# A change to a kernel

A Trainium2 kernel in raw Bass. Each change is traced through the code before it is run; then its result is given, and at the end why.

## The inputs

From the reference program:

~~~python
D_MODEL = 1024
BATCH = 1
SEQ = 256
DEPTH = 1
MEM_LEN = 256
MOBA_HEADS = D_MODEL // 128
MOBA_HEAD_DIM = 64
MOBA_WIDTH = MOBA_HEADS * MOBA_HEAD_DIM
MOBA_BLOCK = 256
MOBA_TOPK = 3
MOBA_Q_CHUNK = 32
GLA_HEADS = 4
GLA_VAL_DIM = (D_MODEL // 2) // GLA_HEADS
GLA_KEY_DIM = GLA_VAL_DIM // 2
GLA_K_WIDTH = GLA_HEADS * GLA_KEY_DIM
GLA_V_WIDTH = GLA_HEADS * GLA_VAL_DIM
GLA_GATE_RANK = 16
GLA_GATE_TEMP = 16.0
GLA_CHUNK = 64
MIX_WIDTH = MOBA_WIDTH + GLA_V_WIDTH
IN_SPLITS = (MOBA_WIDTH, MOBA_WIDTH, MOBA_WIDTH, GLA_K_WIDTH, GLA_K_WIDTH, GLA_V_WIDTH, GLA_V_WIDTH, GLA_GATE_RANK)
IN_WIDTH = 3 * MOBA_WIDTH + 2 * GLA_K_WIDTH + 2 * GLA_V_WIDTH + GLA_GATE_RANK
XATTN_HEADS = 4
XATTN_HEAD_DIM = D_MODEL // XATTN_HEADS
D_FF = 4 * D_MODEL
LN_EPS = 1e-5
RMS_EPS = 1e-6
DEEPNORM_ALPHA = (2.0 * DEPTH) ** 0.25
DEEPNORM_BETA = (8.0 * DEPTH) ** -0.25
kernel_name = "hymba_moba_gla_deepnorm_layer"
_drawn_inputs = setup_inputs
def setup_inputs(seed: int = 0) -> dict:
    key = jax.random.key(seed)
    ks = jax.random.split(key, 32)
    f32 = jnp.float32
    def nrm(k, shape, fan_in, gain=1.0):
        return jax.random.normal(k, shape, f32) * (gain * fan_in ** -0.5)
    L = DEPTH
    b = DEEPNORM_BETA
    in_gains = (1.0, 1.0, b, 1.0, 1.0, b, 1.0, 1.0)
    pieces = [nrm(ks[10 + i], (L, D_MODEL, w), D_MODEL, g) for i, (w, g) in enumerate(zip(IN_SPLITS, in_gains))]
    w_in = jnp.concatenate(pieces, axis=-1)
    xkv = jnp.concatenate([nrm(ks[20], (L, D_MODEL, D_MODEL), D_MODEL), nrm(ks[21], (L, D_MODEL, D_MODEL), D_MODEL, b)], axis=-1)
    return {
        "x": jax.random.normal(ks[0], (BATCH, SEQ, D_MODEL), f32),
        "mem": jax.random.normal(ks[1], (BATCH, MEM_LEN, D_MODEL), f32),
        "w_in": w_in,
        "w_gate_up": nrm(ks[2], (L, GLA_GATE_RANK, GLA_K_WIDTH), GLA_GATE_RANK),
        "b_gate": 0.1 * jax.random.normal(ks[3], (L, GLA_K_WIDTH), f32),
        "gla_norm_g": 1.0 + 0.02 * jax.random.normal(ks[4], (L, GLA_VAL_DIM), f32),
        "w_mix_o": nrm(ks[5], (L, MIX_WIDTH, D_MODEL), MIX_WIDTH, b),
        "ln1_g": 1.0 + 0.02 * jax.random.normal(ks[6], (L, D_MODEL), f32),
        "ln1_b": 0.02 * jax.random.normal(ks[7], (L, D_MODEL), f32),
        "w_xq": nrm(ks[8], (L, D_MODEL, D_MODEL), D_MODEL),
        "w_xkv": xkv,
        "w_xo": nrm(ks[9], (L, D_MODEL, D_MODEL), D_MODEL, b),
        "ln2_g": 1.0 + 0.02 * jax.random.normal(ks[22], (L, D_MODEL), f32),
        "ln2_b": 0.02 * jax.random.normal(ks[23], (L, D_MODEL), f32),
        "w_ff1": nrm(ks[24], (L, D_MODEL, D_FF), D_MODEL, b),
        "w_ff2": nrm(ks[25], (L, D_FF, D_MODEL), D_FF, b),
        "ln3_g": 1.0 + 0.02 * jax.random.normal(ks[26], (L, D_MODEL), f32),
        "ln3_b": 0.02 * jax.random.normal(ks[27], (L, D_MODEL), f32),
    }
def setup_inputs(seed=0):
    import zlib
    import numpy as np
    out = dict(_drawn_inputs(seed))
    spreads = {}
    factors = {'w_gate_up': 2.839,
     'b_gate': 7.089,
     'gla_norm_g': 25.296,
     'ln1_g': 2.716,
     'ln1_b': 2.861,
     'ln2_g': 7.664,
     'ln2_b': 7.863,
     'ln3_g': 7.821,
     'ln3_b': 8.73}
    for name, (base, spread) in spreads.items():
        noise = np.random.default_rng([zlib.crc32(name.encode()), seed]).standard_normal(out[name].shape)
        drawn = base * np.exp(spread * noise) if base else spread * noise
        out[name] = __import__('jax').numpy.asarray(drawn.astype(out[name].dtype))
    for name, factor in factors.items():
        out[name] = (out[name] * factor).astype(out[name].dtype)
    return out
~~~

## The kernel

This version passes the check below. Parts that the changes do not touch are left out, as marked.

~~~python
from contextlib import ExitStack
import numpy as np
import concourse.bass as bass
from concourse import mybir
D = 1024
S = 256
P = 128
HA, DA = 8, 64
HG, DK, DV = 4, 64, 128
CHUNK = 64
RANK = 16
HX, DX = 4, 256
F = 4 * D
GATE_TEMP = 16.0
LN_EPS, RMS_EPS = 1e-5, 1e-6
ALPHA = 2.0 ** 0.25
QA, KA, VA, QG, KG, VG, RG, GL = 0, 512, 1024, 1536, 1792, 2048, 2560, 3072
LEVELS = [64, 32, 16, 8, 4, 2, 1]
SLOPES = [2.0 ** (-8.0 * (h + 1) / HA) for h in range(HA)]
MASKED = -1e36
C_ID, C_DIST, C_MASK = 0, P, P + 3 * P
N_CONST = C_MASK + len(LEVELS) * P
WARM_UP = [512, 512, 128]
G = 8
def shape_constants():
    c = np.zeros((P, N_CONST), np.float32)
    c[:, C_ID:C_ID + P] = np.eye(P)
    q, k = np.arange(P)[:, None], np.arange(S)[None, :]
    c[:, C_DIST:C_DIST + P] = np.where(k[:, :P] <= q, k[:, :P] - q, MASKED)
    c[:, C_DIST + P:C_DIST + 3 * P] = np.where(k <= q + P, k - q - P, MASKED)
    s, t = np.arange(P)[:, None], np.arange(P)[None, :]
    for n, w in enumerate(LEVELS):
        own = (s // (2 * w) == t // (2 * w)) & (s % (2 * w) < w) & (t % (2 * w) >= w)
        c[:, C_MASK + n * P:C_MASK + (n + 1) * P] = own
    return c
CHUNKS = [
    ("w_in", "cols", QG), ("w_in", "cols", QA), ("w_in", "cols", KA), ("w_in", "cols", VA),
    ("w_in", "cols", VG), ("w_in", "cols", RG),
    ("w_xkv", "cols", 0), ("w_xkv", "cols", 512), ("w_xkv", "cols", 1024),
    ("w_mix_o", "rows", 0), ("w_mix_o", "rows", 512),
    ("w_xkv", "cols", 1536),
    ("w_xq", "cols", 0), ("w_xq", "cols", 512),
# ... lines 43 to 70 left out
FRONT_FILLS = (
    [("qg0", 0), ("qg1", 1), ("kg0", 2), ("kg1", 3), ("glr", 4), ("qa0", 5), ("qa1", 6), ("qa2", 7), ("qa3", 4), ("z", 0),
     ("ka0", 1), ("ka1", 2), ("ka2", 3), ("ka3", 0), ("va0", 2)]
    + [(f"score{h}", b) for h, b in enumerate((4, 5, 6, 7, 1, 3, 0, 2))] + [("va1", 4), ("vg0", 5), ("vg1", 1)]
# ... lines 75 to 87 left out
FILL = {}
for _name, _bank in FRONT_FILLS:
    FILL[_name] = (_bank, sum(b == _bank for b, _ in FILL.values()))
# ... lines 91 to 93 left out
FF_BASE = [sum(b == bank for b, _ in FILL.values()) for bank in range(8)]
def build(nc, x, lead, memT, w_in, w_glr, w_gate_up, b_gate, gla_norm_g, w_mix_o, ln1_g, ln1_b, w_xq, w_xkv,
# ... lines 96 to 101 left out
    with ctx:
        def sb(name, shape, dt=f32):
            return ctx.enter_context(nc.sbuf_tensor(name, shape, dt))
        def sem(name):
            return ctx.enter_context(nc.semaphore(name))
        raw = sb("raw", [P, RAW, 2048])
        w_hi = sb("w_hi", [P, 2, 2, 2048], f32r)
        w_lo = sb("w_lo", [P, 2, 2, 2048], f32r)
        actA = sb("actA", [P, 2, 8, S], f32r)
        actA_hi, actA_lo = actA[:, 0], actA[:, 1]
        actB = sb("actB", [P, 2, 8, S], f32r)
        actB_hi, actB_lo = actB[:, 0], actB[:, 1]
        X = sb("X", [P, 2, D])
        wglr = sb("wglr", [P, 8, RANK])
        wgu = sb("wgu", [6 * RANK, 256])
        wgu_split = sb("wgu_split", [6 * RANK, 256], f32r)
        glrT = sb("glrT", [6 * RANK, S], f32r)
        bgate = sb("bgate", [P, 2])
        headsel = sb("headsel", [P, 2])
        gnorm = sb("gnorm", [P, DV])
        negmax = sb("negmax", [P, 2 * HA])
        sums = sb("sums", [P, 2 * HA])
        rsums = sb("rsums", [P, 2 * HA])
        diag = sb("diag", [P, 8])
        ssq = sb("ssq", [P, 8])
# ... lines 127 to 133 stand in the diff
        cmax = sb("cmax", [P, 2 * HX])
        cneg = sb("cneg", [P, 2 * HX])
        csum = sb("csum", [P, 2 * HX])
        crec = sb("crec", [P, 2 * HX])
        with ExitStack() as first:
            const = first.enter_context(nc.sbuf_tensor("const", [P, N_CONST], f32))
            probs = first.enter_context(nc.sbuf_tensor("probs", [P, HA * 384], f32))
            probsT = first.enter_context(nc.sbuf_tensor("probsT", [P, HA * 384], f32))
            qk = first.enter_context(nc.sbuf_tensor("qk", [P, 2048], f32))
            values = first.enter_context(nc.sbuf_tensor("values", [P, 2048], f32))
            gla = first.enter_context(nc.sbuf_tensor("gla", [P, 2560], f32))
            att = first.enter_context(nc.sbuf_tensor("att", [P, 1536], f32))
            reset = first.enter_context(nc.sbuf_tensor("reset", [P, 512], f32))
            qkdiag = first.enter_context(nc.sbuf_tensor("qkdiag", [P, 512], f32))
        again = sb("again", [P, N_CONST + 2 * HA * 384 + 2048 + 2048 + 2560 + 1536 + 512 + 512], f32r)
        at = dict(const=0, probs=N_CONST)
        at["probsT"] = at["probs"] + HA * 384
        at["qk"] = at["probsT"] + HA * 384
        at["values"] = at["qk"] + 2048
        at["gla"] = at["values"] + 2048
        at["att"] = at["gla"] + 2560
        at["reset"] = at["att"] + 1536
        at["qkdiag"] = at["reset"] + 512
        def shared(name, a, b):
            return again[:, at[name] + a:at[name] + b]
# ... lines 159 to 176 left out
        lnb = probsT[:, 2048:3072]
# ... lines 178 to 196 left out
        bank = [ctx.enter_context(nc.psum_tensor(f"bank{b}", [P, 512], f32)) for b in range(8)]
        bank_full = [sem(f"bank_full{b}") for b in range(8)]
        bank_free = [sem(f"bank_free{b}") for b in range(8)]
        raw_in = [sem(f"raw_in{r}") for r in range(RAW)]
        hi_done = sem("hi_done")
        lo_done = sem("lo_done")
        early_in = [sem(f"early_in{n}") for n in range(len(EARLY_LOADS))]
        wglr_zeroed, wglr_hi, wglr_lo = map(sem, ("wglr_zeroed", "wglr_hi", "wglr_lo"))
        wgu_hi, wgu_lo, glr_hi = map(sem, ("wgu_hi", "wgu_lo", "glr_hi"))
        early_hi, early_lo, first_x_hi = sem("early_hi"), sem("early_lo"), sem("first_x_hi")
        pool_lo = sem("pool_lo")
        rows_used = sem("rows_used")
        wglr_in, wgu_in, const_in, masks_in = map(sem, ("wglr_in", "wgu_in", "const_in", "masks_in"))
# ... lines 210 to 215 stand in the diff
        lev_q_zeroed = sem("lev_q_zeroed")
        bias_done, score_done, exp_done, prob_done = map(sem, ("bias_done", "score_done", "exp_done", "prob_done"))
        mix_hi = sem("mix_hi")
        right_done = sem("right_done")
        cright_done, cq_lo_done = sem("cright_done"), sem("cq_lo_done")
        expr_done, gate_done = sem("expr_done"), sem("gate_done")
        expo_done, decay_done, lev_done, qkdiag_done = map(sem, ("expo_done", "decay_done", "lev_done", "qkdiag_done"))
        ssq_done, meansq_done, rms_done, glao_done = map(sem, ("ssq_done", "meansq_done", "rms_done", "glao_done"))
        var_done, rstd_done, ln_done = map(sem, ("var_done", "rstd_done", "ln_done"))
        seeded = sem("seeded")
        yT_lo = sem("yT_lo")
        xT_hi = sem("xT_hi")
        cneg_done, cexp_done, cprob_done = map(sem, ("cneg_done", "cexp_done", "cprob_done"))
        mem_hi, mem_lo, mem_sum = sem("mem_hi"), sem("mem_lo"), sem("mem_sum")
        cq_hi_done, cT_hi_done = sem("cq_hi_done"), sem("cT_hi_done")
        cross_hi = sem("cross_hi")
        small_done, sq_done, hid_hi, hid_lo = map(sem, ("small_done", "sq_done", "hid_hi", "hid_lo"))
# ... lines 233 to 236 left out
        def freed(name):
            return bank_free[FILL[name][0]]
        def wait_out(eng, name):
            b, before = FILL[name]
            eng.wait_ge(bank_free[b], before + 1)
# ... lines 242 to 255 left out
        block_order = list(block_home)
# ... lines 257 to 266 left out
        def _(sp):
            def chunk_source(c, half):
                name, kind, at = CHUNKS[c]
                w = weights[name]
                if kind == "cols":
                    return w[half * 512:(half + 1) * 512, at:at + 512].rearrange("(a p) n -> p a n", p=P)
                return w[at + half * 256:at + (half + 1) * 256, :].rearrange("(a p) n -> p a n", p=P)
            def load(u, src, tiles):
                if u >= RAW:
                    wait_lo(sp, u - RAW)
                sp.dma_start(half_view(u).rearrange("p (a n) -> p a n", a=tiles), src).then_inc(raw_in[u % RAW], 16)
            def load_chunk(c):
                for half in range(2):
                    load(unit(c, half), chunk_source(c, half), 4 if CHUNKS[c][1] == "cols" else 2)
            def load_ln(n):
                g, b = ln_rows[n]
                sp.dma_start(lng, g.partition_broadcast(P)).then_inc(ln_in[n], 16)
                sp.dma_start(lnb, b.partition_broadcast(P)).then_inc(ln_in[n], 16)
            for n, (k0, k1) in enumerate(EARLY_LOADS):
                sp.dma_start(early_raw[:, k0:k1, :].rearrange("p k n -> p (k n)"),
                             lead[:, k0 * EARLY_ROW:k1 * EARLY_ROW]).then_inc(early_in[n], 16)
                if n == WGLR_BEHIND:
                    sp.dma_start(wglr[:].rearrange("p a n -> p (a n)"), w_glr).then_inc(wglr_in, 16)
            load_chunk(1)
            load_chunk(2)
            sp.dma_start(const[:, 0:C_MASK], consts[:, 0:C_MASK]).then_inc(const_in, 16)
            for c in range(3, 6):
                load_chunk(c)
            sp.dma_start(const[:, C_MASK:N_CONST], consts[:, C_MASK:N_CONST]).then_inc(masks_in, 16)
            load(MEM_UNIT, memT.rearrange("(a p) s -> p a s", p=P), 8)
            load_chunk(6)
            sp.dma_start(X[:], x.rearrange("(t p) n -> p t n", p=P)).then_inc(x_in, 16)
# ... lines 299 to 302 left out
            sp.wait_ge(bank_full[FILL["pv1"][0]], FILL["pv1"][1] + 1)
# ... lines 304 to 307 left out
            def load_ff1(u, g):
                sp.dma_start(raw[:, u % RAW, :].rearrange("p (a n) -> p a n", a=4),
                             ff1_src[u % 2][:, :, bass.ds(g * 512, 512)]).then_inc(raw_in[u % RAW], 16)
            def load_ff2(u, g):
                sp.dma_start(raw[:, u % RAW, :].rearrange("p (a n) -> p a n", a=2),
                             w_ff2[bass.ds(g * 512 + (u % 2) * 256, 256), :].rearrange("(a p) n -> p a n", p=P))\
                    .then_inc(raw_in[u % RAW], 16)
            for c, source, g in ((C_FF1_0, load_ff1, 0), (C_FF1_1, load_ff1, 1), (C_FF2_0, load_ff2, 0)):
                for half in range(2):
                    u = unit(c, half)
                    wait_lo(sp, u - RAW)
                    source(u, g)
                if c == C_FF1_0:
                    sp.wait_ge(ln_done, 4)
                    load_ln(1)
            u0 = unit(C_LOOP, 0)
            with sp.Fori(0, G // 2 - 1) as i:
                for n in range(4):
                    for half in range(2):
                        k = 2 * n + half
                        sp.wait_ge(lo_done, i * 8 + lo_count(u0 + k - RAW))
                        if n % 2 == 0:
                            load_ff1(u0 + k, i * 2 + 2 + n // 2)
                        else:
                            load_ff2(u0 + k, i * 2 + 1 + n // 2)
            for half in range(2):
                u = unit(C_LAST, half)
                wait_lo(sp, u - RAW)
                load_ff2(u, G - 1)
            sp.wait_ge(ln_done, 8)
            load_ln(2)
            for t in range(2):
                for n in range(2):
                    sp.wait_ge(ln_done, 8 + 2 * t + n + 1)
                    cols = slice(n * 512, (n + 1) * 512)
                    sp.dma_start(out[t * P:(t + 1) * P, cols], X[:, t, cols]).then_inc(out_done, 16)
            sp.wait_ge(out_done, 64)
        @block.gpsimd
        def _(pool):
            pool.memset(reset[:], 1.0).then_inc(pool_link, 1)
            pool.memset(minus_half[:], -0.5).then_inc(half_done, 1)
            pool.wait_ge(pool_link, 1)
            pool.memset(reset[:, :].rearrange("p (c s) -> p c s", s=CHUNK)[:, :, 0:1], 0.0).then_inc(reset_done, 1)
            pool.memset(headsel[:], 0.0).then_inc(pool_link, 1)
            pool.wait_ge(pool_link, 2)
            pool.memset(headsel[0:64, 0:1], 1.0).then_inc(headsel_done, 1)
            pool.wait_ge(headsel_done, 1)
            pool.memset(headsel[64:128, 1:2], 1.0).then_inc(headsel_done, 1)
            pool.wait_ge(headsel_done, 2)
            pool.memset(wglr_split.bitcast(f32), 0.0).then_inc(wglr_zeroed, 1)
            pool.wait_ge(const_in, 16)
            for h in range(HA):
# ... lines 360 to 370 left out
            for n in range(len(LEVELS) + 1):
                w = LEVELS[n] if n < len(LEVELS) else P
                def part(v, c):
# ... lines 374 to 382 left out
                pool.tensor_tensor(part(lev[n % 2], 0), part(kgT, 0), part(expo[n % 2], 0), ALU.mult).then_inc(lev_done, 1)
                if n == len(LEVELS):
                    pool.tensor_tensor(part(lev[n % 2], 1), part(qgT, 1), part(expo[n % 2], 1), ALU.mult)\
                        .then_inc(lev_done, 1)
                else:
                    for r in range(2):
                        own = slice(64 * r, 64 * r + 64)
# ... lines 390 to 400 left out
            def lo_half(u, half):
                cut = slice(half * 1024, (half + 1) * 1024)
                pool.wait_ge(hi_done, hi_count(u))
                pool.tensor_tensor(w_lo[:, 0, 1, cut], half_view(u)[:, cut], w_hi[:, 0, 1, cut].bitcast(f32),
# ... lines 405 to 410 left out
            for n in range(3):
                if n == 1:
                    pool.wait_ge(ln_done, 4)
                    for half in range(2):
                        lo_half(unit(12, 1), half)
                    lo_half(unit(C_FF1_0, 1), 0)
                for t in range(2):
                    pool.wait_ge(var_done, 2 * n + t + 1)
                    pool.tensor_tensor(rstd[:, n, t, :], vareps[:, n, t, :], minus_half[:, 0:1], ALU.pow)\
                        .then_inc(rstd_done, 1)
                    if n == 1 and t == 0:
                        lo_half(unit(C_FF1_0, 1), 1)
                    if n == 1 and t == 0:
                        wait_out(pool, "yt01")
                        pool.wait_ge(xT_hi, 6)
                        sl = (slice(None), slice(4, 8), slice(0, P))
                        pool.tensor_tensor(actA_lo[sl], yT_half, actA_hi[sl].bitcast(f32), ALU.subtract)\
                            .then_inc(yT_lo, 1)
        @block.scalar
        def _(act):
            def hi(u, dst, chunk=None):
                act.wait_ge(raw_in[u % RAW], raw_count(u))
                if chunk is not None and chunk >= 2:
                    before = chunk - 2
                    if before in ROWS_END:
                        act.wait_ge(rows_used, ROWS_END[before])
                    elif before in CHUNK_END:
                        wait_full(act, CHUNK_END[before])
                    else:
                        act.wait_ge(bank_full[3], FF_BASE[3] + 1)
                act.copy(dst, half_view(u)).then_inc(hi_done, 1)
            def hi_half(c, half):
                hi(unit(c, half), w_hi[:, c % 2, half, :], c)
            def evacuate(name, dst, scale=None):
                b = wait_full(act, name)
                if scale is None:
                    return act.copy(dst, b[:, :]).then_inc(freed(name), 1)
                return act.mul(dst, b[:, :], scale).then_inc(freed(name), 1)
            def right(name):
                b = wait_full(act, name)
                dst, scale = block_home[name]
                if scale is None:
                    act.copy(dst, b[:, S:2 * S]).then_inc(right_done, 1)
                else:
                    act.mul(dst, b[:, S:2 * S], scale).then_inc(right_done, 1)
            act.wait_ge(half_done, 1)
            act.copy(diag[:], minus_half[:])
            for n, k0, k1, a, b in EARLY_CUTS[1:]:
                act.wait_ge(early_in[n], 16)
                act.copy(early_part(actA_hi, w_hi, k0, k1, a, b), early_raw[:, k0:k1, a:b]).then_inc(early_hi, 1)
# ... lines 461 to 480 left out
            act.activation(zabs, zabs, ACT.Exp, scale=-1.0).then_inc(act_link, 1)
# ... lines 482 to 489 left out
            def exps(h):
                for t, (a, b) in enumerate(((0, P), (P, 3 * P))):
# ... lines 492 to 496 left out
                    act.activation(v, v, ACT.Exp, bias=negmax[:, 2 * h + t:2 * h + t + 1], scale=-1.0,
# ... lines 498 to 521 left out
            def exp_r(t):
                b = wait_full(act, f"rg{t}")
                act.activation(sg[:, t, :], b[:, :], ACT.Exp, scale=-1.0).then_inc(expr_done, 1)
# ... lines 525 to 540 left out
            def seed(bank_at, t, c):
                act.mul(bank_at[:, :], X[:, t, c * 512:(c + 1) * 512], ALPHA).then_inc(seeded, 1)
            def decay(n):
                act.wait_ge(expo_done, n + 1)
                act.activation(expo[n % 2], expo[n % 2], ACT.Exp, scale=1.0 / GATE_TEMP).then_inc(decay_done, 1)
# ... lines 546 to 628 left out
            def cexps(h):
                act.wait_ge(cneg_done, h + 1)
                b = wait_full(act, f"cs{h}")
                for t in range(2):
                    i = act.activation(cprobs[:, h, t, :], b[:, t * S:(t + 1) * S], ACT.Exp,
                                       bias=cneg[:, 2 * h + t:2 * h + t + 1], scale=DX ** -0.5,
# ... lines 635 to 658 left out
            def seed_cross(t):
                act.wait_ge(ln_done, 2 * t + 2)
# ... lines 661 to 684 left out
            def hid(g2, f, n):
                act.wait_ge(sq_done, n)
                act.copy(actB_hi[:, 4 * g2 + 2 * f:4 * g2 + 2 * f + 2, :],
                         relu[:, f, :].rearrange("p (m s) -> p m s", m=2)).then_inc(hid_hi, 1)
            def hi_loop(k, half, i):
# ... lines 690 to 693 left out
                else:
                    act.wait_ge(bank_full[3], i * 2 + (FF_BASE[3] + 1 + k // 2))
                act.copy(w_hi[:, (C_LOOP + k) % 2, half, :], raw[:, u % RAW, :]).then_inc(hi_done, 1)
# ... lines 697 to 716 left out
            for t in range(2):
                act.wait_ge(ln_done, 4 + 2 * t + 2)
                for c in range(2):
                    b = 4 + 2 * t + c
                    act.wait_ge(bank_free[b], FF_BASE[b])
                    seed(bank[b], t, c)
            small_terms(0, [n + 1 for n in FF_BASE])
            hid(1, 0, 3)
            small_terms(1, [n + 1 for n in FF_BASE])
            hi_half(C_LOOP, 0)
            hid(1, 1, 4)
            hi_half(C_LOOP, 1)
            with act.Fori(0, G // 2 - 1) as i:
                for g in range(2):
                    n = 4 + 2 * g
                    hi_loop(2 * g + 1, 0, i)
                    hi_loop(2 * g + 1, 1, i)
                    act.wait_ge(hid_lo, i * 4 + (n - 3))
                    small_terms(0, [i * 2 + (n + 2 + g) for n in FF_BASE])
                    hid(g, 0, i * 4 + (n + 1))
                    act.wait_ge(hid_lo, i * 4 + (n - 2))
                    small_terms(1, [i * 2 + (n + 2 + g) for n in FF_BASE])
                    hi_loop(2 * g + 2, 0, i)
                    hid(g, 1, i * 4 + (n + 2))
                    hi_loop(2 * g + 2, 1, i)
        @block.vector
        def _(dve):
            chain = [0]
            def link(ins):
                chain[0] += 1
                ins.then_inc(dve_link, 1)
                dve.wait_ge(dve_link, chain[0])
            def lo(u, dst, hi_part):
                dve.wait_ge(hi_done, hi_count(u))
                dve.tensor_tensor(dst, half_view(u), hi_part.bitcast(f32), ALU.subtract).then_inc(lo_done, 1)
            def lo_half(c, half):
                lo(unit(c, half), w_lo[:, c % 2, half, :], w_hi[:, c % 2, half, :])
            flat = "p a s -> p (a s)"
            dve.wait_ge(early_in[0], 16)
            dve.tensor_copy(actA_hi[:, 0:1, :], early_raw[:, 0:1, 0:S]).then_inc(first_x_hi, 1)
            for n, (load, k0, k1, a, b) in enumerate(EARLY_CUTS):
# ... lines 758 to 761 left out
                dve.tensor_tensor(early_part(actA_lo, w_lo, k0, k1, a, b), early_raw[:, k0:k1, a:b],
                                  early_part(actA_hi, w_hi, k0, k1, a, b).bitcast(f32), ALU.subtract).then_inc(early_lo, 1)
# ... lines 764 to 767 left out
            def left(name):
                b = wait_full(dve, name)
                dve.wait_ge(right_done, block_order.index(name) + 1)
                dst, scale = block_home[name]
                if scale is None:
                    dve.tensor_tensor(dst, b[:, 0:S], dst, ALU.add).then_inc(freed(name), 1)
                else:
                    dve.scalar_tensor_tensor(dst, b[:, 0:S], scale, dst, ALU.mult, ALU.add).then_inc(freed(name), 1)
            low_rows = slice(2 * RANK, 4 * RANK)
# ... lines 777 to 783 left out
            low_rows = slice(4 * RANK, 6 * RANK)
# ... lines 785 to 793 left out
            for f in range(2):
                i = dve.tensor_scalar(zlin[:, f * S:(f + 1) * S], b[:, f * S:(f + 1) * S], bgate[:, f:f + 1], None, ALU.add)
                i.then_inc(freed("z") if f == 1 else dve_link, 1)
            chain[0] += 1
            dve.wait_ge(dve_link, chain[0])
# ... lines 799 to 802 left out
            link(dve.scalar_tensor_tensor(zlin, zlin, 0.0, zabs, ALU.min, ALU.subtract))
            dve.wait_ge(reset_done, 1)
            dve.tensor_tensor_scan(cum, reset[:], zlin, 0.0, ALU.mult, ALU.add).then_inc(cum_done, 1)
# ... lines 806 to 811 left out
            def score(h):
                b = wait_full(dve, f"score{h}")
                dve.wait_ge(bias_done, h + 1)
                for t, (a, e) in enumerate(((0, P), (P, 3 * P))):
                    i = dve.tensor_tensor_reduce(
                        out=probs[:, h * 384 + a:h * 384 + e], in0=b[:, a:e],
                        in1=probsT[:, h * 384 + a:h * 384 + e], scale=-DA ** -0.5, scalar=3e38,
                        op0=ALU.add, op1=ALU.min, accum_out=negmax[:, 2 * h + t:2 * h + t + 1])
                    i.then_inc(score_done if t == 0 else freed(f"score{h}"), 1)
            def norm(h):
                dve.wait_ge(exp_done, 2 * h + 2)
                link(dve.reciprocal(rsums[:, 2 * h:2 * h + 2], sums[:, 2 * h:2 * h + 2]))
                for t, (a, e) in enumerate(((0, P), (P, 3 * P))):
# ... lines 825 to 840 left out
            def exponents(n):
# ... lines 842 to 846 left out
                if n < len(LEVELS) and LEVELS[n] < CHUNK:
# ... lines 848 to 851 left out
                    link(dve.tensor_tensor(ev[:, :, 0, :], mid, cv[:, :, 0, :], ALU.subtract))
# ... lines 853 to 856 left out
                def last(c):
                    return cv[:, :, c, CHUNK - 1:CHUNK].to_broadcast([P, 2, CHUNK])
                if n < len(LEVELS):
                    for c in (0, 2):
                        link(dve.tensor_tensor(ev[:, :, c, :], last(c), cv[:, :, c, :], ALU.subtract))
                    link(dve.tensor_copy(ev[:, :, 1, :], cv[:, :, 1, :]))
                    dve.tensor_copy(ev[:, :, 3, :], cv[:, :, 3, :]).then_inc(expo_done, 1)
                else:
                    link(dve.tensor_tensor(ev[:, :, 0, :], last(0), cv[:, :, 0, :], ALU.subtract))
                    link(dve.tensor_tensor(ev[:, :, 0, :], ev[:, :, 0, :], last(1), ALU.add))
                    link(dve.tensor_tensor(ev[:, :, 1, :], last(1), cv[:, :, 1, :], ALU.subtract))
                    link(dve.tensor_copy(ev[:, :, 2, :], cv[:, :, 2, :]))
                    dve.tensor_tensor(ev[:, :, 3, :], cv[:, :, 3, :], last(2), ALU.add).then_inc(expo_done, 1)
# ... lines 870 to 882 left out
            def silu(t):
                dve.wait_ge(expr_done, t + 1)
                v = sg[:, t, :]
                link(dve.tensor_scalar(v, v, 1.0, None, ALU.add))
                link(dve.reciprocal(v, v))
                b = wait_full(dve, f"rg{t}")
                dve.tensor_tensor(v, v, b[:, :], ALU.mult).then_inc(freed(f"rg{t}"), 1)
            def mix(n, name):
                b = wait_full(dve, name)
                dve.wait_ge(mix_hi, n + 1)
                sl = (slice(None), slice(2 * n, 2 * n + 2), slice(None)) if n < 2 else \
                    (slice(None), slice(4, 8), slice((n - 2) * P, (n - 1) * P))
# ... lines 895 to 925 left out
            def memk_sum(h):
                wait_out(dve, f"xk{h}1")
                parts = [(0, 1), (1, 2)] if h == 0 else [(0, 2)]
                for a, b in parts:
                    v = memk_halves[h][:, a:b]
                    i = dve.tensor_tensor(memkT[:, 2 * h + a:2 * h + b, :], v[:, :, 0, :], v[:, :, 1, :], ALU.add)
                    if b < 2:
                        link(i)
# ... lines 934 to 941 left out
            for t in range(2):
                b = bank[FILL[f"av{t}"][0]]
                for h in range(HG):
                    v = vg[:, t, h * DV:(h + 1) * DV]
                    k = 4 * t + 2 * (h // 2) + h % 2
                    i = dve.scalar_tensor_tensor(v, v, diag[:, k:k + 1], b[:, h * DV:(h + 1) * DV], ALU.mult, ALU.add)
                    i.then_inc(dve_link if h < HG - 1 else freed(f"av{t}"), 1)
                chain[0] += HG - 1
            for t in range(2):
                dve.wait_ge(ssq_done, 4 * t + 4)
                dve.wait_ge(dve_link, chain[0])
                dve.tensor_scalar(meansq[:, 4 * t:4 * t + 4], ssq[:, 4 * t:4 * t + 4], 1.0 / DV, RMS_EPS,
                                  ALU.mult, ALU.add).then_inc(meansq_done, 1)
# ... lines 955 to 958 left out
                    v = vg[:, t, h * DV:(h + 1) * DV]
                    dve.scalar_tensor_tensor(v, v, rms[:, 4 * t + h:4 * t + h + 1], sg[:, t, h * DV:(h + 1) * DV],
                                             ALU.mult, ALU.mult).then_inc(glao_done, 1)
            lo_half(10, 0)
            mix(2, "gt0")
            mix(3, "gt1")
            lo_half(10, 1)
            lo_half(11, 0)
            lo_half(11, 1)
            def half_stats(n, t, c, banks):
                b, full, _ = banks[c]
                dve.wait_ge(full[0], full[1])
                dve.bn_stats(stats[:, n, t, c, :], b[:, :]).then_inc(dve_link, 1)
# ... lines 972 to 978 stand in the diff
                kept = [X[:, t, c] if n == 0 else b[:, :] for c, (b, _, _) in zip(cols, banks)]
                for v, c, (b, _, free) in zip(kept, cols, banks):
                    dve.scalar_tensor_tensor(v, b[:, :], mv[:, n, t, 0:1], lng[:, c],
                                             ALU.subtract, ALU.mult).then_inc(free, 1)
                dve.wait_ge(rstd_done, 2 * n + t + 1)
                for v, c, (_, full, free) in zip(kept, cols, banks):
                    dve.wait_ge(free, full[1])
# ... lines 986 to 993 stand in the diff
                         (bank_full[FILL[f"{name}{t}{c}"][0]], FILL[f"{name}{t}{c}"][1] + 1),
                         freed(f"{name}{t}{c}")) for c in range(2)]
            def xpose(n, name):
                t, c = divmod(n % 4, 2)
                b = wait_full(dve, name)
                dve.wait_ge(xT_hi, n + 1)
                sl = (slice(None), slice(4 * c, 4 * c + 4), slice(t * P, (t + 1) * P))
                dve.tensor_tensor(actA_lo[sl], b[:, :].rearrange("p (m s) -> p m s", m=4),
                                  actA_hi[sl].bitcast(f32), ALU.subtract).then_inc(freed(name), 1)
            dve.wait_ge(x_in, 16)
            layer_norm(0, 0, front_banks(0, "mo"))
            layer_norm(0, 1, front_banks(1, "mo"))
            xpose(0, "xt00")
# ... lines 1007 to 1015 left out
            def cq_left(h, m):
# ... lines 1017 to 1019 left out
                dve.tensor_tensor(v, b[:, 0:S], v, ALU.add).then_inc(freed(f"xq{h}{m}"), 1)
            def cq(h):
                sl = (slice(None), slice(2 * h, 2 * h + 2), slice(None))
# ... lines 1023 to 1039 left out
            def cmaxes(h):
                b = wait_full(dve, f"cs{h}")
                link(dve.tensor_reduce(cmax[:, 2 * h:2 * h + 2], b[:, :].rearrange("p (t m) -> p t m", t=2),
                                       AX.X, ALU.max))
                dve.tensor_scalar(cneg[:, 2 * h:2 * h + 2], cmax[:, 2 * h:2 * h + 2], -DX ** -0.5, None, ALU.mult)\
                    .then_inc(cneg_done, 1)
            def cnorm(h):
                dve.wait_ge(cexp_done, h + 1)
                wait_out(dve, f"cs{h}")
                link(dve.reciprocal(crec[:, 2 * h:2 * h + 2], csum[:, 2 * h:2 * h + 2]))
# ... lines 1050 to 1094 left out
            def square(f, small, free):
                for m in range(2):
                    v = relu[:, f, m * S:(m + 1) * S]
                    dve.wait_ge(small_done, small + (2 * f + m + 1))
                    dve.tensor_tensor(v, bank[2 * f + m][:, 0:S], v, ALU.add).then_inc(bank_free[2 * f + m], 1)
                for m in range(2):
                    dve.wait_ge(bank_free[2 * f + m], free[2 * f + m])
                dve.scalar_tensor_tensor(relu[:, f, :], relu[:, f, :], 0.0, relu[:, f, :], ALU.max, ALU.mult)\
                    .then_inc(sq_done, 1)
            def hid(g2, f, n):
                dve.wait_ge(hid_hi, n)
                sl = (slice(None), slice(4 * g2 + 2 * f, 4 * g2 + 2 * f + 2), slice(None))
                dve.tensor_tensor(actB_lo[sl], relu[:, f, :].rearrange("p (m s) -> p m s", m=2),
                                  actB_hi[sl].bitcast(f32), ALU.subtract).then_inc(hid_lo, 1)
            def lo_loop(k, half, i):
# ... lines 1110 to 1112 left out
                dve.tensor_tensor(w_lo[:, c % 2, half, :], raw[:, u % RAW, :], w_hi[:, c % 2, half, :].bitcast(f32),
# ... lines 1114 to 1138 left out
            square(0, 0, [n + 1 for n in FF_BASE])
            hid(1, 0, 3)
            square(1, 0, [n + 1 for n in FF_BASE])
# ... lines 1142 to 1144 left out
            with dve.Fori(0, G // 2 - 1) as i:
                for g in range(2):
# ... lines 1147 to 1149 left out
                    square(0, i * 8 + (4 + 4 * g), [i * 2 + (n + 2 + g) for n in FF_BASE])
                    hid(g, 0, i * 4 + (n + 1))
                    square(1, i * 8 + (4 + 4 * g), [i * 2 + (n + 2 + g) for n in FF_BASE])
# ... lines 1153 to 1155 left out
            for t in range(2):
                layer_norm(2, t, [(bank[4 + 2 * t + c], (bank_full[4 + 2 * t + c], FF_BASE[4 + 2 * t + c] + 1), bank_free[4 + 2 * t + c])
                                  for c in range(2)])
        @block.tensor
        def _(pe):
            def begin(name):
                b, before = FILL[name]
                if before:
                    pe.wait_ge(bank_free[b], before)
                return bank[b]
            def full(name):
                return bank_full[FILL[name][0]]
            def three(dst, stat, mov, start, stop, on=False):
                pe.matmul(dst, stat[0], mov[0], start=start, stop=False, skip_group_check=on)
                pe.matmul(dst, stat[0], mov[1], start=False, stop=False, skip_group_check=on)
                return pe.matmul(dst, stat[1], mov[0], start=False, stop=stop, skip_group_check=on)
            def turn(dst, src, first):
                return pe.matmul(dst, src, ident, start=first, stop=True, is_transpose=True, skip_group_check=True)
            def weight(c, k, a, b):
                return [w[:, c % 2, k // 4, (k % 4) * 512 + a:(k % 4) * 512 + b] for w in (w_hi, w_lo)]
            def weight_rows(c, k, a, b):
                return [w[:, c % 2, k // 2, (k % 2) * 1024 + a:(k % 2) * 1024 + b] for w in (w_hi, w_lo)]
            A, B = (actA_hi, actA_lo), (actB_hi, actB_lo)
            def features(c, step, src, name, ready=None, between=None):
                b = begin(name)
                for m in range(2):
                    if m == 1 and between is not None:
                        between()
                    for k in range(8):
# ... lines 1185 to 1188 left out
                        i = three(b[:, m * S:(m + 1) * S], weight(c, k, (2 * step + m) * P, (2 * step + m + 1) * P),
                                  [a[:, k, :] for a in src], m == 0 and k == 0, k == 7, on=True)
                i.then_inc(full(name), 1)
            def tokens(c, t, src, name, between={}):
                b = begin(name)
                for k in range(8):
# ... lines 1195 to 1198 left out
                    i = three(b[:, :], [a[:, k, t * P:(t + 1) * P] for a in src], weight(c, k, 0, 512), k == 0, k == 7)
                i.then_inc(full(name), 1)
            def rows(c, part, src, names, base, seeds, between={}):
                for t in range(2):
                    for n in range(2):
                        b = bank[FILL[names[2 * t + n]][0]]
                        if part == 0:
                            pe.wait_ge(seeded, seeds + 2 * t + n + 1)
                        for k in range(4):
# ... lines 1208 to 1211 left out
                            i = three(b[:, :], [a[:, base + k, t * P:(t + 1) * P] for a in src],
                                      weight_rows(c, k, n * 512, (n + 1) * 512), False, part == 1 and k == 3, on=True)
                        if part == 1:
                            i.then_inc(full(names[2 * t + n]), 1)
# ... lines 1216 to 1229 left out
            banks = [begin(name) for name in first_names]
            b = begin("glr")
            def low_rank(a):
# ... lines 1233 to 1237 left out
                if a == 4:
                    i.then_inc(full("glr"), 1)
            pe.wait_ge(first_x_hi, 1)
            for m in range(4):
                if m % 2 == 0:
                    pe.wait_ge(early_hi, early_count(1, EARLY_ROW if m else S + 256) - 1)
                pe.matmul(banks[m][:, 0:S], weight(0, 0, m * P, (m + 1) * P)[0], actA_hi[:, 0, :],
                          start=True, stop=False, skip_group_check=True)
            pe.wait_ge(early_lo, early_count(1, S))
            for m in range(4):
                pe.matmul(banks[m][:, S:2 * S], weight(0, 0, m * P, (m + 1) * P)[0], actA_lo[:, 0, :],
                          start=False, stop=False, skip_group_check=True)
            for k in range(8):
                if k >= 6:
                    low_rank(4 * k - 24)
                if k > 0:
                    pe.wait_ge(early_lo, early_count(k + 1 if k < 6 else 8, S))
                    pe.wait_ge(early_hi, early_count(k + 1, EARLY_ROW) - 1)
                    for m in range(4):
                        high(0, banks[m], k, m)
                pe.wait_ge(early_lo, early_count(k + 1, EARLY_ROW))
                for m in range(4):
                    i = low(0, banks[m], k, m)
                    if k == 7:
                        i.then_inc(full(first_names[m]), 1)
            qa = [f"qa{m}" for m in range(4)]
            banks = []
            def queries(half):
                wait_hi(unit(1, half))
                for k in range(4 * half, 4 * half + 4):
                    for m in range(4):
                        if k == 0:
                            banks.append(begin(qa[m]))
                        high(1, banks[m], k, m)
                wait_lo(pe, unit(1, half))
                for k in range(4 * half, 4 * half + 4):
                    for m in range(4):
                        i = low(1, banks[m], k, m)
                        if k == 7:
                            i.then_inc(full(qa[m]), 1)
# ... lines 1278 to 1283 left out
            i.then_inc(full("z"), 1)
            queries(1)
            for m in range(4):
# ... lines 1287 to 1295 left out
                i.then_inc(full(f"ka{m}"), 1)
            def score(h):
                b = begin(f"score{h}")
                r = slice(64 * (h % 2), 64 * (h % 2) + 64)
                pe.matmul(b[:, 0:P], qaT[r, h // 2, 0:P], kaT[r, h // 2, 0:P], start=True, stop=True)
                pe.matmul(b[:, P:3 * P], qaT[r, h // 2, P:S], kaT[r, h // 2, :], start=True, stop=True)\
                    .then_inc(full(f"score{h}"), 1)
            def transpose_probs(h):
# ... lines 1304 to 1307 left out
                i.then_inc(full(f"pt{h}"), 1)
# ... lines 1309 to 1329 left out
            i.then_inc(full("diag"), 1)
# ... lines 1331 to 1333 left out
            for n in range(2):
                b = begin(f"pv{n}")
                for h in range(4 * n, 4 * n + 4):
                    r = slice(64 * (h % 2), 64 * (h % 2) + 64)
# ... lines 1338 to 1342 left out
                i.then_inc(full(f"pv{n}"), 1)
            def level(n):
# ... lines 1345 to 1350 left out
                i.then_inc(full(f"lv{n}"), 1)
            wait_lo(pe, MEM_UNIT)
            def off():
                pe.wait_ge(lev_done, 3 * len(LEVELS) + 2)
                banks = [begin("off0"), begin("off1")]
                for f in range(2):
                    for r in range(2):
                        v = lev[1][64 * r:64 * r + 64, f * S:(f + 1) * S]
                        i = pe.matmul(banks[r][:, f * P:(f + 1) * P], v[:, 0:P], v[:, P:S], start=True, stop=True)
                        if f == 1:
                            i.then_inc(full(f"off{r}"), 1)
            def memory_keys(h, m):
                c, at = 6 + h // 2, 2 * (h % 2) + m
                b = begin(f"xk{h}{m}")
                for k in range(8):
                    if at == 0 and k % 4 == 0:
                        wait_hi(unit(c, k // 4))
                    high(c, b, k, at, actB)
                for k in range(8):
                    if at == 0 and k % 4 == 0:
                        wait_lo(pe, unit(c, k // 4))
                    i = low(c, b, k, at, actB)
                i.then_inc(full(f"xk{h}{m}"), 1)
# ... lines 1374 to 1387 left out
            tokens(8, 0, B, "xv00", between={4: lambda: level(6)})
            off()
            tokens(8, 1, B, "xv01")
            for name in ("vg0", "vg1", "off0", "off1", "lv6"):
                wait_out(pe, name)
            for t in range(2):
                b = begin(f"av{t}")
                for h in range(HG):
                    c = slice(h * DV, (h + 1) * DV)
# ... lines 1397 to 1399 left out
                i.then_inc(full(f"av{t}"), 1)
# ... lines 1401 to 1403 left out
            def transpose_gla():
                for t in range(2):
# ... lines 1406 to 1409 left out
                    i.then_inc(full(f"gt{t}"), 1)
# ... lines 1411 to 1414 left out
            def transpose_x(n, t, name, halves=(0, 1)):
                for c in halves:
                    b = begin(f"{name}{t}{c}")
                    pe.wait_ge(ln_done, 4 * n + 2 * t + c + 1)
                    for m in range(4):
                        i = turn(b[:, m * P:(m + 1) * P], X[:, t, (4 * c + m) * P:(4 * c + m + 1) * P], m == 0)
                    i.then_inc(full(f"{name}{t}{c}"), 1)
            tokens(11, 0, B, "xv10")
            transpose_x(0, 0, "xt")
            tokens(11, 1, B, "xv11", between={4: lambda: transpose_x(0, 1, "xt")})
            def keys(h):
                return [v.rearrange("p (m s) -> p m s", m=2) for v in (mem_hi_pieces[h], mem_lo_pieces[h])]
            def cscore(h):
# ... lines 1428 to 1432 left out
                for t in range(2):
                    for d in range(2):
                        i = three(b[:, t * S:(t + 1) * S],
                                  [q[:, 2 * h + d, t * P:(t + 1) * P] for q in (cq_hi, cq_lo)],
                                  [k[:, d, :] for k in keys(h)], d == 0, d == 1)
                i.then_inc(full(f"cs{h}"), 1)
            def ctranspose(h):
# ... lines 1440 to 1444 left out
                i.then_inc(full(f"cpt{h}"), 1)
            def cvalues(h):
                b = begin(f"cpv{h}")
                wait_out(pe, f"cpt{h}")
                for d in range(2):
                    for m in range(2):
                        k, at = 4 + 2 * (h // 2) + m, h % 2 * DX + d * P
                        i = three(b[:, d * S:(d + 1) * S],
                                  [v[:, at:at + P] for v in (mem_hi_pieces[k], mem_lo_pieces[k])],
                                  [p[:, h, m, :] for p in (cprobsT_hi, cprobsT_lo)], m == 0, m == 1)
                i.then_inc(full(f"cpv{h}"), 1)
            def normed(name):
                return lambda c: [wait_out(pe, f"{name}{t}{c}") for t in range(2)]
            def block(c, m, name, ready=None):
# ... lines 1459 to 1469 left out
                i.then_inc(full(name), 1)
# ... lines 1471 to 1494 left out
            rows(14, 0, B, xo, 0, 4, between={
# ... lines 1496 to 1499 left out
            rows(15, 1, B, xo, 4, 4, between={(3, 2): lambda: transpose_x(1, 0, "yt", [0]), (3, 3): lambda: transpose_x(1, 0, "yt", [1])})
# ... lines 1501 to 1504 left out
            def transpose_hidden():
                for t in range(2):
# ... lines 1507 to 1510 left out
                    i.then_inc(full(f"ht{t}"), 1)
            def ff1(par, lo_need, free_need, between=None):
                for m in range(4):
                    pe.wait_ge(bank_free[m], free_need[m])
                    for k in range(8):
# ... lines 1516 to 1518 left out
                        pe.matmul(bank[m][:, :].rearrange("p (h s) -> p h s", h=2), w_hi[:, par, k // 4, a:a + P],
                                  actA[:, :, k, :], start=k == 0, stop=False, skip_group_check=True)
                    if m == 2 and between is not None:
                        between()
                for m in range(4):
                    for k in range(8):
                        a = (k % 4) * 512 + m * P
                        i = pe.matmul(bank[m][:, S:2 * S], w_lo[:, par, k // 4, a:a + P], actA_hi[:, k, :],
                                      start=False, stop=k == 7, skip_group_check=True)
                    i.then_inc(bank_full[m], 1)
            def ff2(g2, par, lo_need, hid_need=None, first=False, last=False):
                if not first:
                    pe.wait_ge(hid_lo, hid_need)
                for t in range(2):
                    for n in range(2):
# ... lines 1534 to 1545 stand in the diff
                    i.then_inc(rows_used, 1)
            def need(c):
                return [lo_count(unit(c, half)) for half in range(2)]
            ff1(C_FF1_1 % 2, need(C_FF1_1), FF_BASE, between=transpose_hidden)
            ff2(0, C_FF2_0 % 2, need(C_FF2_0), first=True)
            with pe.Fori(0, G // 2 - 1) as i:
                for g in range(2):
                    c = C_LOOP + 2 * g
                    ff1(c % 2, [i * 8 + n for n in need(c)], [i * 2 + (n + 1 + g) for n in FF_BASE])
                    ff2(1 - g, (c + 1) % 2, [i * 8 + n for n in need(c + 1)], i * 4 + (2 + 2 * g))
            ff2(1, C_LAST % 2, need(C_LAST), 2 * G - 2, last=True)
def kernel(**inputs):
    import concourse.bacc as bacc
    from concourse.bass_utils import run_bass_kernel_spmd
# ... lines 1560 to 1576 left out
~~~

## The check

Each version is built for the chip and then run in the instruction-level simulator with its race detector on. The run must end, and the outputs must be finite and agree with the reference within bounds. A version can fail by a data race, a semaphore race, a deadlock, NaN or inf, wrong values, a read of memory that it has not written, or a refusal by the build. The simulator fills memory that was never written with NaN and refuses most reads of bytes that still belong to an earlier tile.

## Change 1, to the kernel above

~~~diff
--- before.py
+++ after.py
@@ -127,7 +127,7 @@
         meansq = sb("meansq", [P, 8])
         rms = sb("rms", [P, 8])
         minus_half = sb("minus_half", [P, 8])
-        stats = sb("stats", [P, 3, 2, 2, 6])
+        stats = sb("stats", [P, 3, 2, 3, 6])
         mv = sb("mv", [P, 3, 2, 2])
         vareps = sb("vareps", [P, 3, 2, 1])
         rstd = sb("rstd", [P, 3, 2, 1])
@@ -210,6 +210,7 @@
         small_in, x_in = sem("small_in"), sem("x_in")
         ln_in = [sem(f"ln_in{n}") for n in range(3)]
         out_done = sem("out_done")
+        quarter_full = sem("quarter_full")
         dve_link, act_link, pool_link = sem("dve_link"), sem("act_link"), sem("pool_link")
         zabs_done, softplus_done, cum_done = map(sem, ("zabs_done", "softplus_done", "cum_done"))
         reset_done, att_zeroed, headsel_done, half_done = map(sem, ("reset_done", "att_zeroed", "headsel_done", "half_done"))
@@ -972,7 +973,8 @@
                 chain[0] += 1
             def normalize(n, t, banks):
                 dve.wait_ge(dve_link, chain[0])
-                link(dve.bn_aggr(mv[:, n, t, :], stats[:, n, t, :, :].rearrange("p c k -> p (c k)")))
+                groups = 3 if n == 2 and t == 1 else 2
+                link(dve.bn_aggr(mv[:, n, t, :], stats[:, n, t, 0:groups, :].rearrange("p c k -> p (c k)")))
                 dve.tensor_scalar(vareps[:, n, t, :], mv[:, n, t, 1:2], LN_EPS, None, ALU.add).then_inc(var_done, 1)
                 dve.wait_ge(ln_in[n], 32)
                 cols = [slice(c * 512, (c + 1) * 512) for c in range(2)]
@@ -986,8 +988,15 @@
                     dve.scalar_tensor_tensor(X[:, t, c], v, rstd[:, n, t, :], lnb[:, c],
                                              ALU.mult, ALU.add).then_inc(ln_done, 1)
             def layer_norm(n, t, banks):
-                for c in range(2):
+                for c in range(1 if n == 2 and t == 1 else 2):
                     half_stats(n, t, c, banks)
+                if n == 2 and t == 1:
+                    b, full, _ = banks[1]
+                    dve.wait_ge(quarter_full, 1)
+                    dve.bn_stats(stats[:, n, t, 1, :], b[:, 0:256]).then_inc(dve_link, 1)
+                    dve.wait_ge(full[0], full[1])
+                    dve.bn_stats(stats[:, n, t, 2, :], b[:, 256:512]).then_inc(dve_link, 1)
+                    chain[0] += 2
                 normalize(n, t, banks)
             def front_banks(t, name):
                 return [(bank[FILL[f"{name}{t}{c}"][0]],
@@ -1534,12 +1543,22 @@
                         b = bank[4 + 2 * t + n]
                         if first:
                             pe.wait_ge(seeded, 8 + 2 * t + n + 1)
-                        for k in range(4):
+                        end = last and t == 1 and n == 1
+                        for k in range(2 if end else 4):
                             if t == 0 and n == 0 and k % 2 == 0:
                                 pe.wait_ge(lo_done, lo_need[k // 2])
                             i = three(b[:, :], [a[:, 4 * g2 + k, t * P:(t + 1) * P] for a in B],
                                       [w[:, par, k // 2, (k % 2) * 1024 + n * 512:(k % 2) * 1024 + (n + 1) * 512]
                                        for w in (w_hi, w_lo)], False, last and k == 3, on=True)
+                        for part in range(2 if end else 0):
+                            for k in range(2, 4):
+                                at = (k % 2) * 1024 + n * 512 + part * 256
+                                i = three(b[:, part * 256:(part + 1) * 256],
+                                          [a[:, 4 * g2 + k, t * P:(t + 1) * P] for a in B],
+                                          [w[:, par, 1, at:at + 256] for w in (w_hi, w_lo)],
+                                          False, part == 1 and k == 3, on=True)
+                            if part == 0:
+                                i.then_inc(quarter_full, 1)
                         if last:
                             i.then_inc(bank_full[4 + 2 * t + n], 1)
                 if not last:
~~~

### Trace

1. The hunks.
- Hunk 1: `stats` grows from `[P, 3, 2, 2, 6]` to `[P, 3, 2, 3, 6]` in SBUF.
- Hunk 2: a new semaphore `quarter_full`.
- Hunk 3: `normalize` aggregates `stats[:, n, t, 0:groups, :]`, with `groups` 3 for n=2, t=1 and 2 otherwise; writes `mv`, increments `dve_link`.
- Hunk 4: `layer_norm(2, 1)` runs `half_stats` for c=0 only, then two `bn_stats` on `banks[1]`: columns 0:256 after `quarter_full`, columns 256:512 after `bank_full`; `chain[0] += 2`.
- Hunk 5: in `ff2` with `last`, t=1, n=1, the k loop stops at 2; k=2,3 run per 256-column part; part 0 increments `quarter_full`, part 1 increments `bank_full[7]`.

2. Space and semaphore. `stats` grows by 3·2·1·6·4 = 144 bytes per partition, from 288 to 432. The total cannot be formed, since `RAW` is left out. One more semaphore joins well under a hundred visible ones; the Trainium skill, "Trainium Kernel Development and Optimization", gives 256 per NeuronCore. Neither is a fault on the printed lines.

3. Is every aggregated slot of `stats` written first? For n=0, 1 and for n=2, t=0, `half_stats` writes `stats[:, n, t, c, :]` for c=0,1 and `0:groups` reads 0:2. The slice `0:2` of a dimension of 3 with k=6 has step 6 and inner length 6, so `"p c k -> p (c k)"` merges into 12 contiguous elements. For n=2, t=1, slot 0 comes from `half_stats`, slots 1 and 2 from the new `bn_stats`, and `0:3` reads 18 elements. Slot 2 of the other five pairs is never written and never read. The calls for n=1 stand in left-out lines; they reach `stats` through `half_stats` and `normalize`, whose indices remain valid.

4. Does `dve_link` still count right? Let `chain[0]` be m on entry to `layer_norm(2, 1)`. `half_stats` increments once and sets m+1. The two new instructions each carry `.then_inc(dve_link, 1)`, and `chain[0] += 2` gives m+3. `normalize` opens with `dve.wait_ge(dve_link, chain[0])`, so `bn_aggr` starts after all three statistics complete. The count matches, and the three write disjoint slots.

5. Which bank, and which weights? `banks[1]` for t=1 is `bank[4 + 2*1 + 1]` = bank 7, and `ff2` with t=1, n=1 has `b = bank[7]`. The new loop by hand:
- part 0, k=2: `at` = 0 + 512 + 0 = 512, weights 512:768, output 0:256.
- part 0, k=3: `at` = 1024 + 512 = 1536, weights 1536:1792, output 0:256.
- part 1, k=2: `at` = 768, weights 768:1024, output 256:512.
- part 1, k=3: `at` = 1792, weights 1792:2048, output 256:512.
The old code read 512:1024 for k=2 and 1536:2048 for k=3, with `k // 2` = 1, which is the literal 1 in `w[:, par, 1, ...]`. The union is the same and the largest index is 2048, the width of `w_hi`. The waits on `lo_done` sit at t=0, n=0 and are untouched. The arithmetic is unchanged.

6. Accumulation flags. Every new matmul passes `start=False`, as every `ff2` matmul does, so no written-bit is cleared between the parts, and each column of bank 7 receives the same terms in the same order as before. Part 0 ends without `stop`, with `on=True` setting `skip_group_check`. No value changes through the flags.

7. Can the waits be met? `quarter_full` has one increment, on the last matmul of part 0, in the call `ff2(1, C_LAST % 2, ..., last=True)` outside the `Fori`; it has one wait, for 1. `end` is false in every other call, where `range(2 if end else 0)` is empty and `i` stays the k=3 matmul. With `end`, `i` after the loop is the last matmul of part 1, which takes `bank_full[7]`; each instruction carries a single increment. PE waits on nothing from DVE in this stretch, so no cycle forms and the wait has one possible source.

8. What does PE do to bank 7 after `quarter_full` rises? The order on PE is: six matmuls on 0:512 (k=0,1), six on 0:256, the increment of `quarter_full`, then six on 256:512, then the increment of `bank_full[7]`. Part 1 has no `pe.wait_ge` before it. On DVE the order is `half_stats(2, 1, 0)` on bank 6, `dve.wait_ge(quarter_full, 1)`, `bn_stats(..., b[:, 0:256])`, and only then `dve.wait_ge(full[0], full[1])`. The read of 0:256 is ordered after all writes to those columns, since matmuls complete in program order. It is not ordered with the six matmuls of part 1: DVE has not yet waited on `bank_full[7]`, and PE never waits for the read.

9. Do disjoint columns make that safe? The read covers bytes 0 to 1023 and the writes bytes 1024 to 2047 of the same `[P, 512]` f32 tensor, one 2 KiB bank, both on all 128 partitions and so on all four quadrants. The Trainium skill, "PSUM — Partial Sum Buffer", states that two engines on one bank and quadrant at once raise a collision error even at disjoint columns, that the hardware does not arbitrate, and that the guard must go by bank and quadrant rather than by address. Its allowance for reading a partial sum mid-group holds for a synchronised read, and here only one side is synchronised. An earlier DVE wait might cover part 1 by accident: `normalize(2, 0)` waits on `ln_in[2]`, `rstd_done` and banks 4 and 5, and `half_stats` waits on `bank_full[6]`. `load_ln(2)` follows `ln_done` 8, the loads of `C_LAST` and nothing on bank 7. All these sources precede part 1 or are independent of it. The pair of accesses is unordered on every schedule, even where DVE happens to arrive late.

10. The remaining places. The second `bn_stats` on 256:512 follows the wait on `bank_full[7]` and is ordered. The in-place writes to `b[:, :]` in `normalize` come after both statistics through `dve_link`. `bn_aggr` now combines groups of 512, 256 and 256 elements; whether it weighs unequal counts correctly the Trainium skill does not say. Both halves of unequal size estimate nearly the same mean and variance, and any error there would show only at the output, after the access of step 9.

11. Weighing. Counts, indices, shapes and written slots close in steps 3 to 7. The open fault is the VectorE read of bank 7, columns 0:256, against the TensorE writes to bank 7, columns 256:512, with no semaphore between them. It is structural and is met before the possible value error of step 10. The doubt is whether the detector reports it when the two accesses do not overlap in simulated time, as DVE may still be busy with t=0. The forecast is a PSUM bank conflict, reported as a data race.

Verdict before the run: it fails with a data race (chance of passing: 20 in 100).

### Result

The version failed with a data race.

~~~text
PsumBankConflict: PSUM bank conflict (core 0): DVE READ(bank7) and the earlier PE WRITE(bank7) both use PSUM bank 7, partitions 0-31, and nothing orders them: the earlier instruction is PE instruction #2071 and engine DVE is only synchronized with PE instructions through #2065.
Prior Instruction I-3620 :  PE Matmult out=[dt.float32@bank7_set+256:[[512, 128], [1, 256]]] in=[dt.float32r@w_hi_set+7936:[[8192, 128], [1, 256]], dt.float32r@actB_set+3968:[[4096, 128], [1, 128]]] start_tensor_calc=False stop_tensor_calc=True tile_size=(128, 128) tile_position=(0, 0)  update:S[bank_full7]++1
Current Instruction I-1650 : DVE BNStats wait:S[quarter_full]>=1 out=[dt.float32@stats_set+96:[[108, 128], [1, 6]]] in=[dt.float32@bank7_set:[[512, 128], [1, 256]]]  update:S[dve_link]++1
~~~

## Trying a fix

Steps 8 and 9 found this fault. DVE I-1650, waiting only for `quarter_full`, reads bank 7 columns 0:256. PE I-3620 (#2071), part 1's last matmul, writes 256:512, while DVE is synchronized only through #2065. The repair tried here orders the read before part 1: `quarter_read` makes PE wait.

~~~diff
--- before.py
+++ after.py
@@ -211,5 +211,5 @@
         ln_in = [sem(f"ln_in{n}") for n in range(3)]
         out_done = sem("out_done")
-        quarter_full = sem("quarter_full")
+        quarter_full, quarter_read = sem("quarter_full"), sem("quarter_read")
         dve_link, act_link, pool_link = sem("dve_link"), sem("act_link"), sem("pool_link")
         zabs_done, softplus_done, cum_done = map(sem, ("zabs_done", "softplus_done", "cum_done"))
@@ -994,8 +994,9 @@
                     b, full, _ = banks[1]
                     dve.wait_ge(quarter_full, 1)
-                    dve.bn_stats(stats[:, n, t, 1, :], b[:, 0:256]).then_inc(dve_link, 1)
+                    dve.bn_stats(stats[:, n, t, 1, :], b[:, 0:256]).then_inc(quarter_read, 1)
                     dve.wait_ge(full[0], full[1])
                     dve.bn_stats(stats[:, n, t, 2, :], b[:, 256:512]).then_inc(dve_link, 1)
-                    chain[0] += 2
+                    chain[0] += 1
+                    dve.wait_ge(quarter_read, 1)
                 normalize(n, t, banks)
             def front_banks(t, name):
@@ -1552,4 +1553,6 @@
                                        for w in (w_hi, w_lo)], False, last and k == 3, on=True)
                         for part in range(2 if end else 0):
+                            if part == 1:
+                                pe.wait_ge(quarter_read, 1)
                             for k in range(2, 4):
                                 at = (k % 2) * 1024 + n * 512 + part * 256
~~~

PE starts part 1 only after the early statistics have completed, and DVE reads the rest after `bank_full[7]`. The new wait needs banks 4 to 6, the last norm parameters and `rstd`, none of which needs part 1, so no cycle is visible. `dve_link` now counts one new statistic and `quarter_read` the other. The remaining risks are one more semaphore and `bn_aggr` over unequal groups, which the race may have hidden; both seem moderate. Chance of passing: 85 in 100.

The patched version passed the check.

The run confirms that waiting on `quarter_read` before part 1 removes the conflict. It was not run on a chip. The patch cures the fault: the read of bank 7 ends before part 1 writes there. It keeps the early statistics of columns 0:256 but gives up their overlap with part 1, and PE now also waits behind the `t == 0` normalization in DVE's order. No second place shows the slip.

## Why change 1 failed

The rule comes from the Trainium skill, "PSUM — Partial Sum Buffer": two engines must be ordered per bank and quadrant, disjoint columns included. Before the change, `half_stats` waited for `bank_full[7]`, raised by the last matmul into the bank, before reading any column.

On a chip, an overlap in time raises a collision error and the reader mostly gets wrong data; whether these two overlap there is not run.

The trace in hindsight. Steps 8 and 9 decided it, and they hold. Step 2's "well under a hundred" is not shown: the printed lines create 87 semaphores besides the new one and besides `raw_in` and `early_in`, whose lengths are not printed; the forecast does not rest on it. Step 5's offset 1792 and step 8's count of six match the message.

The result settles step 11's doubt: the message rests on missing order and calls the write earlier, so it cites no overlap in simulated time. Step 10's "Both halves of unequal size" is wrong: there are three groups, one of 512 columns and two of 256, and no printed line shows that their means and variances are nearly the same. Its question on unequal `bn_aggr` groups was not reached by the failing run. The patched version keeps the groups of 512, 256 and 256 and passed, so their result agrees with the reference within the check's bounds. Step 3 rested on left-out lines for the n=1 calls, and step 2 on the unprinted `RAW`.

To carry over. When a change splits a matmul output into column parts of one PSUM bank so that another engine starts reading early, list the matmuls into that bank and quadrant that follow the new increment. If any remains with no wait ordering it against the read, the read conflicts, whatever its columns.
